# A change to a kernel

A Trainium2 kernel in raw Bass. Each change is traced through the code before it is run; then its result is given, and at the end why.

## The inputs

From the reference program:

~~~python
D_MODEL = 1024
BATCH = 1
SEQ = 256
DEPTH = 2
N_MIXERS = 2
N_GLA_LAYERS = (DEPTH + 1) // 2
N_DIFF_LAYERS = DEPTH // 2
RMS_EPS = 1e-6
GLA_HEADS = 4
GLA_DK = D_MODEL // 2 // GLA_HEADS
GLA_DV = D_MODEL // GLA_HEADS
GLA_GATE_RANK = 16
GLA_TAU = 16.0
GLA_CHUNK = 64
GLA_QK = GLA_HEADS * GLA_DK
GLA_V = GLA_HEADS * GLA_DV
GLA_IN = 2 * GLA_QK + 2 * GLA_V + GLA_GATE_RANK
DIFF_HEADS = D_MODEL // 128
DIFF_DH = 64
DIFF_DV = 2 * DIFF_DH
DIFF_QK = 2 * DIFF_HEADS * DIFF_DH
DIFF_VW = DIFF_HEADS * DIFF_DV
DIFF_IN = 2 * DIFF_QK + DIFF_VW
ROPE_DIMS = DIFF_DH // 4
ROPE_THETA = 500000.0
Q_BLOCK = 128
PEER_HEADS = 8
PEER_NKEYS = 128
PEER_N_EXPERTS = PEER_NKEYS * PEER_NKEYS
PEER_DKEY = 128
PEER_TOPK = 16
PEER_TOKEN_BLOCK = 128
kernel_name = "hybrid_gla_diffattn_peer"
_drawn_inputs = setup_inputs
def setup_inputs(seed: int = 0) -> dict:
    key = jax.random.key(seed)
    ks = jax.random.split(key, 24)
    f32 = jnp.float32
    D = D_MODEL
    def nrm(k, shape, scale):
        return jax.random.normal(k, shape, f32) * scale
    x = jax.random.normal(ks[0], (BATCH, SEQ, D), f32)
    positions = jnp.broadcast_to(jnp.arange(SEQ, dtype=jnp.int32)[None, :], (BATCH, SEQ))
    return {
        "x": x,
        "positions": positions,
        "norm_mix": 1.0 + nrm(ks[1], (DEPTH, D), 0.02),
        "norm_ffn": 1.0 + nrm(ks[2], (DEPTH, D), 0.02),
        "norm_final": 1.0 + nrm(ks[3], (D,), 0.02),
        "gla_w_in": nrm(ks[4], (N_GLA_LAYERS, D, GLA_IN), D ** -0.5),
        "gla_w_gate_up": nrm(ks[5], (N_GLA_LAYERS, GLA_GATE_RANK, GLA_QK), GLA_GATE_RANK ** -0.5),
        "gla_b_gate": nrm(ks[6], (N_GLA_LAYERS, GLA_QK), 0.1),
        "gla_norm": 1.0 + nrm(ks[7], (N_GLA_LAYERS, GLA_HEADS, GLA_DV), 0.02),
        "gla_w_out": nrm(ks[8], (N_GLA_LAYERS, GLA_V, D), GLA_V ** -0.5),
        "diff_w_in": nrm(ks[9], (N_DIFF_LAYERS, D, DIFF_IN), D ** -0.5),
        "diff_lambda_q1": nrm(ks[10], (N_DIFF_LAYERS, DIFF_DH), 0.1),
        "diff_lambda_k1": nrm(ks[11], (N_DIFF_LAYERS, DIFF_DH), 0.1),
        "diff_lambda_q2": nrm(ks[12], (N_DIFF_LAYERS, DIFF_DH), 0.1),
        "diff_lambda_k2": nrm(ks[13], (N_DIFF_LAYERS, DIFF_DH), 0.1),
        "diff_norm": 1.0 + nrm(ks[14], (N_DIFF_LAYERS, DIFF_HEADS, DIFF_DV), 0.02),
        "diff_w_out": nrm(ks[15], (N_DIFF_LAYERS, DIFF_VW, D), DIFF_VW ** -0.5),
        "peer_w_query": nrm(ks[16], (DEPTH, D, PEER_HEADS * 2 * PEER_DKEY), D ** -0.5),
        "peer_sub_keys": nrm(ks[17], (DEPTH, PEER_HEADS, 2, PEER_NKEYS, PEER_DKEY), PEER_DKEY ** -0.5),
        "peer_u": nrm(ks[18], (DEPTH, PEER_N_EXPERTS, D), D ** -0.5),
        "peer_v": nrm(ks[19], (DEPTH, PEER_N_EXPERTS, D), PEER_HEADS ** -0.5),
    }
def setup_inputs(seed=0):
    import zlib
    import numpy as np
    out = dict(_drawn_inputs(seed))
    spreads = {}
    factors = {'norm_final': 3.006, 'diff_lambda_q1': 6.422, 'diff_norm': 3.406}
    for name, (base, spread) in spreads.items():
        noise = np.random.default_rng([zlib.crc32(name.encode()), seed]).standard_normal(out[name].shape)
        drawn = base * np.exp(spread * noise) if base else spread * noise
        out[name] = __import__('jax').numpy.asarray(drawn.astype(out[name].dtype))
    for name, factor in factors.items():
        out[name] = (out[name] * factor).astype(out[name].dtype)
    return out
~~~

## The kernel

This version passes the check below. Parts that the changes do not touch are left out, as marked.

~~~python
import math
from contextlib import ExitStack
import numpy as np
import concourse.bass as bass
from concourse import mybir
P = 128
D = 1024
KD = D // P
SEQ = 256
NT = SEQ // P
EPS = 1e-6
NEG = -3.0e38
# ... lines 13 to 15 left out
DH, DDH, DDV = 8, 64, 128
ROPE, THETA = 16, 500000.0
PH, NK, TOPK = 8, 128, 16
HP = 2 * PH
SLOTS = PH * TOPK
PICKS = NT * SLOTS
NEXP = NK * NK
DIAGS = 8
LIST = 2 * TOPK
LISTS = SLOTS // LIST
TILES = 2 * NT
ROWS = TILES * SLOTS
FILL_NS = 1000
START = (0, 128, 256, 384)
BASE = (134, 262)
FINAL = 434
LANDED = 4
APART = 2
AHEAD = 7
TICKS = ROWS + LANDED + 4
IN_T, IN_STEP, TURN = 5, 0.65, 1.5
# ... lines 37 to 42 stand in the diff
FFN_T = OUT_END[1] + 1
# ... lines 44 to 55 stand in the diff
UNITS = (("q", 0), ("q", 1), ("k", 0), ("k", 1), ("v", 0), ("v", 1), ("r", 0), ("r", 1), ("v", 2), ("out", 0),
         ("out", 1), ("query", 0), ("v", 3), ("scores", 0), ("r", 2), ("r", 3), ("out", 2), ("out", 3), ("query", 1), ("scores", 1), ("query", 2),
# ... lines 58 to 64 stand in the diff
SUM_T = [n + LANDED + SUM_LAG for n in range(ROWS)]
WBLK = KD * 512
A_Q, A_K, A_V, A_R, A_HX, A_KEYT = 24576, 25600, 26624, 28672, 28672, 30720
A_WQ = 8192
A_AT, A_ST, A_KN = (2560, 0), (3072, 512, 1536), 4096
A_QRY, A_SC = 2560, (3072, 3584, 0, 512)
A_HN, A_CAND, A_EQ = 26624, 28672, 29184
A_FIRST = (28928, 29440)
L_GG, L_TS, L_TI, L_TIF, L_BS, L_BP, L_PAF, L_IJ, L_SM, L_END = 0, 256, 320, 384, 448, 480, 512, 576, 640, 644
# ... lines 74 to 86 left out
ROW = 2 * D
# ... lines 88 to 90 left out
def homes():
    home, turn, before, last, used = [], [], [], {}, {}
    for n in range(ROWS):
        if n < len(FIRST):
            at = FIRST[n]
        elif n < SLOTS:
            at = EARLY[(n - len(FIRST)) % len(EARLY)]
        else:
            at = LATE[(n - SLOTS) % len(LATE)]
# ... lines 100 to 106 left out
SUMMED = [n for n in range(ROWS) if n not in ADDED]
# ... lines 108 to 111 left out
def trunk_kernel(nc, x, x_t, gains_t, positions, norm_ffn, norm_final,
# ... lines 113 to 116 left out
    i32, u32 = mybir.dt.int32, mybir.dt.uint32
    ALU, ACT, AX = mybir.AluOpType, mybir.ActivationFunctionType, mybir.AxisListType
    ctx = ExitStack()
    with ctx:
# ... lines 121 to 123 left out
        def S(name):
            if name not in sems:
                sems[name] = ctx.enter_context(nc.semaphore(name))
            return sems[name]
        arena = sb("arena", [P, 32768])
        h = sb("h", [P, NT, D])
        hnT = sb("hnT", [P, NT, KD, P])
        raw = sb("raw", [P, 4, D])
# ... lines 132 to 135 left out
        hrows = sb("hrows", [P, NT, D])
        gains = sb("gains", [P, 60])
        stat = sb("stat", [P, 66])
        gate_up = hrows[0:GRANK, 1, 0:GH * GDK]
        gate_low = hrows[0:GRANK, 1, GH * GDK:GH * GDK + SEQ]
        pos_i = sb("pos_i", [P, NT], i32)
        w_glr = sb("w_glr", [P, KD, GRANK])
        g_e3 = sb("g_e3", [P, D])
        work = sb("work", [P, 8 * D])
# ... lines 145 to 157 left out
        ST_SS, ST_V, ST_Y, ST_T, ST_DEC, ST_Y0 = 0, 8, 16, 24, 32, 64
# ... lines 159 to 163 left out
        def half_block(n, k):
            place = half_at(n)
            if place == "work3":
                return x1(X_KEPT, k * 512, 512) if k < 2 else words[:, D + (k - 2) * 512:D + (k - 1) * 512]
            return ar(place + k * 512, 512)
        def x1(unit, off=0, n=D):
            return work[:, unit * D + off:unit * D + off + n]
# ... lines 171 to 185 left out
        def u_row(n):
            return pair(n)[:, 0:D]
        def v_row(n):
            return pair(n)[:, D:ROW]
# ... lines 190 to 197 left out
        def _(sp):
# ... lines 199 to 208 left out
            sp.dma_start(hrows[:, 1, :], norm_ffn[0].rearrange("(a n) -> a n", a=1).broadcast_to([P, D])
# ... lines 210 to 219 left out
            def load_halves(m, first, w, blocks):
                for j in range(2 * blocks):
                    n = HALVES * m + first + j
                    if n == 0:
                        sp.wait_ge(S("listed"), NT * LISTS)
                    if n % HALVES in KEPT:
                        if m:
                            continue
                        if KEPT[n] in EARLY:
                            sp.wait_ge(S("v_used"), summed_to(max(p for p in range(SLOTS) if HOME[p] == KEPT[n])))
# ... lines 230 to 232 left out
                    if half_at(n) == "work3":
                        for at0, part in ((0, x1(X_KEPT)), (D, words[:, D:2 * D])):
                            sp.dma_start(part, w[j // 2][:, c0 + at0:c0 + at0 + D]
# ... lines 236 to 244 left out
            sp.dma_start(out[0, 0:P, :], ar(A_FINAL, D)).then_inc(S("out_stored"), 16)
            sp.wait_ge(S("out_ready"), 2)
            sp.dma_start(out[0, P:2 * P, 0:512], ar(A_FINAL + D, 512)).then_inc(S("out_stored"), 16)
# ... lines 248 to 250 left out
        def _(pool):
# ... lines 252 to 277 left out
            for n in range(ROWS - APART):
# ... lines 279 to 292 left out
                if n == SLOTS:
# ... lines 294 to 299 left out
                pool.indirect_dma_start(
                    pair(n), None, table,
                    bass.IndirectOffsetOnAxis(ap=places[:, o:o + 1].bitcast(u32), axis=0)
                    ).then_inc(S(f"pair_loaded_{HOME[n]}"), 16)
            half_rows = peer_uv.rearrange("l e (w d) -> (l e w) d", w=2)
            for n in range(ROWS - APART, ROWS):
                pool.wait_ge(S("v_used"), summed_to(BEFORE[n]))
                o = n - (ROWS - APART)
                pool.indirect_dma_start(
                    u_row(n), None, half_rows,
                    bass.IndirectOffsetOnAxis(ap=apart_u[:, o:o + 1].bitcast(u32), axis=0)
                    ).then_inc(S(f"u_loaded{n}"), 16)
            for n in range(ROWS - APART, ROWS):
                o = n - (ROWS - APART)
                pool.indirect_dma_start(
                    v_row(n), None, half_rows,
                    bass.IndirectOffsetOnAxis(ap=apart_v[:, o:o + 1].bitcast(u32), axis=0)
                    ).then_inc(S(f"pair_loaded_{HOME[n]}"), 16)
        @block.tensor
        def _(pe):
# ... lines 320 to 393 left out
            def gla_kv(n):
# ... lines 395 to 402 left out
                for hh in range(GH):
                    o = (2, 0, 0)[n] * BANK + hh * GDV
                    last = nc.tensor.matmul(
                        bank_all[:, o:o + GDV],
                        arena[r0:r0 + GCH, A_KN + (m * GH + hh) * P:A_KN + (m * GH + hh + 1) * P],
                        arena[r0:r0 + GCH, A_V + m * D + hh * GDV:A_V + m * D + (hh + 1) * GDV],
                        start=True, stop=True)
                last.then_inc(S("kv_done"), 1)
            def gla_out(m):
# ... lines 412 to 416 left out
                for hh in range(GH):
                    o = 2 * BANK + hh * GDV
                    nc.tensor.matmul(bank_all[:, o:o + GDV], ar(A_AT[m] + hh * P, P), ar(A_V + m * D + hh * GDV, GDV),
# ... lines 420 to 428 left out
            def o_transposes(m):
# ... lines 430 to 432 left out
                for k in range(KD):
# ... lines 434 to 436 left out
                    last = nc.tensor.transpose(bank_all[:, c:c + P], ar(A_R + m * D + k * P, P), ident[:])
# ... lines 438 to 455 left out
            def query(m, b, beside=None):
# ... lines 457 to 460 left out
                for g in range(4):
                    for k in range(KD):
                        if n in QUERY_T:
                            at(QUERY_T[n] + query_ticks(n) * (KD * g + k + 1) / (4 * KD))
                        last = nc.tensor.matmul(dst[:, g * P:(g + 1) * P], query_block(b)[:, k * 512 + g * P:k * 512 + (g + 1) * P],
                                                ar(A_HN + m * D + k * P, P), start=(k == 0), stop=(k == KD - 1))
# ... lines 467 to 478 left out
            def expert_sum(n):
                tile = n // SLOTS
                if n % SLOTS == 0 and tile >= NT:
# ... lines 482 to 487 left out
                for half in range(2):
                    last = nc.tensor.matmul(bank(2 * (tile % NT) + half),
                                            diags[:, slot * P:(slot + 1) * P],
                                            v_row(n)[:, half * 512:(half + 1) * 512],
                                            start=(n == SUMMED[0] or n % SLOTS == 0), stop=(n % SLOTS == SLOTS - 1))
                    if n == ROWS - 1 and half == 0:
# ... lines 494 to 496 left out
            def at(t):
                nonlocal summed
                while summed < ROWS and SUM_T[summed] < int(t):
                    if summed not in ADDED:
                        expert_sum(summed)
                    summed += 1
# ... lines 503 to 527 left out
            def diff(m, t):
                def scores(n):
                    hh = n % DH
                    if n % DH:
# ... lines 532 to 540 left out
                def attn_transposes(n):
                    pe.wait_ge(S("attn_ready"), n + 1)
                    if n >= 2:
                        pe.wait_ge(S("attnT_ready"), n - 1)
                    for kt in range(m + 1):
                        last = nc.tensor.transpose(bank(2 * m + n % 2)[:, kt * P:(kt + 1) * P],
                                                   x1(X_ATT, n % 2 * 256 + kt * P, P), ident[:])
                    last.then_inc(S("attn_transposed"), 1)
                def outputs(n):
                    hh = n % DH
                    pe.wait_ge(S("attnT_ready"), n + 1)
                    for kt in range(m + 1):
                        last = nc.tensor.matmul(bank_all[:, 4 * BANK + hh * P:4 * BANK + (hh + 1) * P],
                                                x1(X_ATT, 512 + n % 2 * 256 + kt * P, P),
                                                ar(A_DV + kt * D + hh * DDV, DDV),
# ... lines 556 to 570 stand in the diff
                pe.wait_ge(S("mix_rows"), m + 1)
                if m == 0:
                    pe.wait_ge(S("scores_out"), 4 * NT)
                turn(x1(X_HX), 4, "mix_turned")
                at(t + IN_T)
                pe.wait_ge(S("mix_T"), m + 1)
                for b in range(6):
                    if b == 4:
# ... lines 579 to 581 left out
                    if b > 3:
                        pe.wait_ge(S("in1_evicted"), 6 * m + b - 1)
                    block1(t + IN_END[b] - KD * IN_STEP, bank((6, 7, 4, 5, 4, 5)[b]))
                at(t + IN_END[5])
                pe.wait_ge(S("rope_ready"), 2 * m + 2)
                pe.wait_ge(S("q_T"), m + 1)
                turn(x1(X_K), 6, "k_turned")
                at(t + ATT_T)
# ... lines 590 to 595 stand in the diff
                at(t + OUT_T + 1)
                pe.wait_ge(S("o1_T"), m + 1)
                for b in range(2):
                    block1(t + OUT_END[b] - KD * IN_STEP, bank(4 + b))
                gain_rows(G_FFN + KD, 6, "gains_spread")
                at(t + FFN_T + 3)
                pe.wait_ge(S("ffn1_rows"), m + 1)
                turn(hrows[:, m, :], 6, "ffn1_turned")
# ... lines 604 to 682 left out
            at(QUERY_T[2])
# ... lines 684 to 691 left out
            at(QUERY_T[7] + QUERY_TICKS + 2)
# ... lines 693 to 699 left out
        def _(act):
# ... lines 701 to 706 left out
            def root(n, width):
                act.wait_ge(S("mean_ready"), n)
                A(stat[:, ST_T:ST_T + width], stat[:, ST_V:ST_V + width], ACT.Sqrt).then_inc(S("root_ready"), 1)
            def hx_rows():
                act.preload_act_table(ACT.Sqrt)
                act.wait_ge(S("x0_loaded"), 16)
                A(raw[:, 0, :], h[:, 0, :], ACT.Square, accum_out=stat[:, ST_SS:ST_SS + 1]
                  ).then_inc(S("squares_summed"), 1)
                root(1, NT)
# ... lines 716 to 741 left out
            def first_scores_out(half):
                if half == 0:
                    act.wait_ge(S("scale_ready"), 3)
# ... lines 745 to 769 left out
            def squared(m):
                return ar(A_HN + D, D) if m else spare[:, 0:D]
            def o_squares(m):
                act.wait_ge(S("gla_o_done"), m + 1)
                for hh in range(GH):
                    last = A(squared(m)[:, hh * GDV:(hh + 1) * GDV],
                             bank_all[:, 2 * BANK + hh * GDV:2 * BANK + (hh + 1) * GDV], ACT.Square,
                             accum_out=stat[:, ST_SS + hh:ST_SS + hh + 1])
                last.then_inc(S("o_squares"), 1)
            def o_root(m):
                act.preload_act_table(ACT.Sqrt)
                root(2 + 2 * m, GH)
# ... lines 782 to 787 left out
            def squares2(m):
                act.wait_ge(S("out_out"), 2 * m + 2)
                A(squared(m), h[:, m, :], ACT.Square, accum_out=stat[:, ST_SS:ST_SS + 1]
                  ).then_inc(S("squares_summed"), 1)
                root(3 + 2 * m, 1)
# ... lines 793 to 798 left out
            def hn2_turned(half):
                act.wait_ge(S("hn2_transposed"), half + 1)
                A(ar(A_HN + D + half * 512, 512), bank(2 + half), ACT.Copy).then_inc(S("hn2T_ready"), 1)
# ... lines 802 to 829 left out
            def at(t):
                nonlocal ticks, acted, raised
                while ticks < int(t):
                    while raised < TILES * LISTS and needed_at(raised) <= ticks:
                        gate_exps(raised)
                        raised += 1
                    while acted < ROWS and acted + LANDED <= ticks:
                        expert_weight(acted)
                        acted += 1
                    ticks += 1
            def evicted(dst, src, done, scale=1.0):
                A(dst, src, ACT.Copy, scale=scale).then_inc(S(done), 1)
            def gained1(turned, m, b, gain, done):
                act.wait_ge(S(turned), m + 1)
                for k in range(KD):
# ... lines 845 to 854 stand in the diff
                if n >= 2:
                    act.wait_ge(S("attn_ready"), n - 1)
                for half in range(2):
                    last = A(x1(X_P, n % 2 * 512 + half * 256, w), x1(X_S, n % 2 * 512 + half * 256, w), ACT.Exp,
                             bias=stat[:, 52 + (n % 2) * 2 + half:53 + (n % 2) * 2 + half],
                             accum_out=stat[:, 56 + (n % 2) * 2 + half:57 + (n % 2) * 2 + half])
# ... lines 861 to 888 stand in the diff
                    at(t + IN_END[b])
                    act.wait_ge(S("half_used"), 24 * m + 2 * (b + 1))
                    evicted(x1((X_Q, X_K)[b // 2], b % 2 * 512, 512) if b < 4 else ar(A_DV + m * D + b % 2 * 512, 512),
                            bank((6, 7, 4, 5, 4, 5)[b]), "in1_evicted", DDH ** -0.5 if b < 2 else 1.0)
                    if b == 4:
                        act.wait_ge(S("q_turned"), m + 1)
                        evicted(x1(X_QT), bank(6, 2), "q_T")
                act.wait_ge(S("k_turned"), m + 1)
# ... lines 897 to 907 stand in the diff
                for b in range(4):
                    at(t + Q_END[b])
                    act.wait_ge(S("half_used"), 24 * m + 16 + 2 * (b + 1))
                    evicted(x1(X_QRY, b * 512, 512), bank(4 + b), "qry1_evicted")
                    at(t + Q_END[b] + (2 if b < 3 else 1))
                    act.wait_ge(S("scores1_done"), 4 * m + b + 1)
                    evicted(x1(X_SC, b * 512, 512), bank(4 + b), "sc1_evicted")
            def rows_copied():
# ... lines 916 to 960 left out
            at(QUERY_T[1] + query_ticks(1))
            query_out(1)
            scores_out(1)
            at(QUERY_T[2] + query_ticks(2))
# ... lines 965 to 968 left out
            for n in range(3, 4 * NT):
                at(QUERY_T[n] + 4)
                scores_out(n - 1)
                at(QUERY_T[n] + query_ticks(n))
                query_out(n)
            at(QUERY_T[7] + QUERY_TICKS + 2)
            scores_out(4 * NT - 1)
            for m in range(NT):
                layer1(m)
# ... lines 978 to 984 stand in the diff
            act.wait_ge(S("h_updated"), 7)
            A(x1(X_HX, 0, 512), h[:, 1, 0:512], ACT.Square, accum_out=stat[:, ST_SS:ST_SS + 1]
              ).then_inc(S("squares_summed"), 1)
            act.wait_ge(S("h_updated"), 8)
            A(x1(X_HX, 512, 512), h[:, 1, 512:1024], ACT.Square, accum_out=stat[:, ST_SS + 1:ST_SS + 2]
              ).then_inc(S("squares_summed"), 1)
            root(13, 1)
            act.wait_ge(S("last_gained"), 1)
            act.wait_ge(S("scale_ready"), 13)
            A(ar(A_FINAL + D + 512, 512), x1(X_K, 0, 512), ACT.Copy, scale=stat[:, ST_Y:ST_Y + 1]
              ).then_inc(S("last_scaled"), 1)
            act.wait_ge(S("last_scaled"), 1)
            act.dma_start(out[0, P:2 * P, 512:1024], ar(A_FINAL + D + 512, 512)).then_inc(S("last_stored"), 16)
        @block.vector
        def _(dve):
            V = nc.vector
            chain = 0
            def link(ins):
                nonlocal chain
                chain += 1
                ins.then_inc(S("dve_chain"), 1)
                dve.wait_ge(S("dve_chain"), chain)
            def rsqrt(ss, v, y, t, n, width, roots):
                V.tensor_scalar(stat[:, v:v + n], stat[:, ss:ss + n], 1.0 / width, EPS, ALU.mult, ALU.add
                                ).then_inc(S("mean_ready"), 1)
                dve.wait_ge(S("mean_ready"), roots)
                dve.wait_ge(S("root_ready"), roots)
                link(V.reciprocal(stat[:, y:y + n], stat[:, t:t + n]))
                link(V.scalar_tensor_tensor(out=stat[:, t:t + n], in0=stat[:, y:y + n], scalar=-0.5,
                                            in1=stat[:, y:y + n], op0=ALU.mult, op1=ALU.mult))
# ... lines 1015 to 1020 stand in the diff
                dve.wait_ge(S("x1_loaded"), 16)
                link(V.tensor_tensor_reduce(out=raw[:, 1, :], in0=h[:, 1, :], in1=h[:, 1, :], scale=1.0,
                                            scalar=0.0, op0=ALU.mult, op1=ALU.add,
                                            accum_out=stat[:, ST_SS + 1:ST_SS + 2]))
                dve.wait_ge(S("squares_summed"), 1)
                rsqrt(ST_SS, ST_V, ST_Y, ST_T, NT, D, 1)
                dve.wait_ge(S("ident_ready"), 1)
                for m in range(NT):
                    V.tensor_scalar(ar(A_HX + m * P, P), ident[:], stat[:, ST_Y + m:ST_Y + m + 1], None, ALU.mult
# ... lines 1030 to 1040 left out
            def gla_z():
                dve.wait_ge(S("gate_done"), 1)
                for hh in range(GH):
                    last = V.tensor_scalar(g_z[:, hh * SEQ:(hh + 1) * SEQ], bank_all[:, hh * SEQ:(hh + 1) * SEQ],
                                           gains[:, G_BG + hh:G_BG + hh + 1], None, ALU.add)
                last.then_inc(S("z_ready"), 1)
            def gla_ones():
                link(V.memset(g_ones, 1.0))
                link(V.memset(chunked(g_ones)[:, :, 0], 0.0))
            def gla_scan():
                dve.wait_ge(S("z_ready"), 1)
                dve.wait_ge(S("ln_ready"), 1)
                link(V.scalar_tensor_tensor(out=g_z, in0=g_z, scalar=0.0, in1=g_t, op0=ALU.min, op1=ALU.subtract))
                link(V.tensor_tensor_scan(g_cum, g_ones, g_z, 0.0, ALU.mult, ALU.add))
# ... lines 1055 to 1069 left out
            def gla_causal():
                for m in range(NT):
                    link(V.memset(ar(A_AT[m], GH * P), 0.0))
                dve.wait_ge(S("const"), 3)
                for m in range(NT):
                    dve.wait_ge(S("aT_done"), m + 1)
                    for hh in range(GH):
                        last = V.copy_predicated(ar(A_AT[m] + hh * P, P), causalT[:].bitcast(i32),
                                                 bank_all[:, (m * GH + hh) * P:(m * GH + hh + 1) * P])
                    last.then_inc(S("aT_ready"), 1)
            def gla_state(n):
# ... lines 1081 to 1085 left out
                for hh in range(GH):
                    last = V.scalar_tensor_tensor(
                        out=ar(A_ST[n] + hh * GDV, GDV), in0=ar(A_ST[n - 1] + hh * GDV, GDV),
                        scalar=stat[:, ST_DEC + hh * NCH + n:ST_DEC + hh * NCH + n + 1],
                        in1=bank_all[:, hh * GDV:(hh + 1) * GDV], op0=ALU.mult, op1=ALU.add)
                last.then_inc(S("states_ready"), 1)
            def o_rows(m):
                dve.wait_ge(S("o_squares"), m + 1)
                rsqrt(ST_SS, ST_V, ST_Y, ST_T, GH, GDV, 2 + 2 * m)
                for hh in range(GH):
                    o = ar(A_R + m * D + hh * GDV, GDV)
                    if hh % 2 == 0:
                        dve.wait_ge(S("r_out"), 2 * m + hh // 2 + 1)
                    last = V.scalar_tensor_tensor(
                        out=o, in0=bank_all[:, 2 * BANK + hh * GDV:2 * BANK + (hh + 1) * GDV],
                        scalar=stat[:, ST_Y + hh:ST_Y + hh + 1], in1=o, op0=ALU.mult, op1=ALU.mult)
# ... lines 1102 to 1109 left out
            def add_out(m, half):
# ... lines 1111 to 1113 left out
                V.tensor_tensor(hs, hs, bank(unit_bank("out", n)), ALU.add).then_inc(S("out_out"), 1)
            def hn2_rows(m):
                y = ST_Y if m else ST_Y0
                dve.wait_ge(S("squares_summed"), 2 + m)
                rsqrt(ST_SS, ST_V, y, ST_T, 1, D, 3 + 2 * m)
# ... lines 1119 to 1129 left out
            inv = [float(np.float32(THETA) ** np.float32(-i / ROPE)) for i in range(0, ROPE, 2)]
            two_pi = 2 * math.pi
            c1 = 6.28125
            c2 = float(np.float32(np.round((two_pi - c1) * 2 ** 20) / 2 ** 20))
            c3 = float(np.float32(two_pi - c1 - c2))
# ... lines 1135 to 1137 left out
            def angles():
                dve.wait_ge(S("pos_loaded"), 16)
                link(V.tensor_copy(early[:, posf:posf + NT], pos_i[:]))
# ... lines 1141 to 1143 left out
                link(last)
            def reduced(s):
                r, k, a = rt[:, 16 * s:16 * s + 16], early[:, kk + 16 * s:kk + 16 * s + 16], early[:, ang:ang + 16]
                link(V.tensor_scalar(k, a, 1 / two_pi, 0.25 * s, ALU.mult, ALU.add))
                link(V.tensor_scalar(k, k, magic, None, ALU.add))
                link(V.tensor_scalar(k, k, magic, None, ALU.subtract))
                link(V.scalar_tensor_tensor(out=r, in0=k, scalar=-c1, in1=a, op0=ALU.mult, op1=ALU.add))
                link(V.scalar_tensor_tensor(out=r, in0=k, scalar=-c2, in1=r, op0=ALU.mult, op1=ALU.add))
                link(V.scalar_tensor_tensor(out=r, in0=k, scalar=-c3, in1=r, op0=ALU.mult, op1=ALU.add))
                link(V.tensor_scalar(r, r, math.pi / 2 * s, 3.1415925, ALU.add, ALU.min))
                link(V.tensor_scalar(r, r, -3.1415925, None, ALU.max))
                if s:
                    V.memset(rt[:, 32:64], 0.0).then_inc(S("angles_ready"), 1)
            def lam_dots():
                dve.wait_ge(S("lam_loaded"), 64)
                for s in range(2):
                    link(V.tensor_tensor_reduce(out=early[:, 512:576], in0=early[:, 256 + 128 * s:320 + 128 * s],
                                                in1=early[:, 320 + 128 * s:384 + 128 * s], scale=1.0, scalar=0.0,
                                                op0=ALU.mult, op1=ALU.add, accum_out=stat[:, 48 + s:49 + s]))
                V.memset(stat[:, 60:61], 0.0).then_inc(S("lam_dots"), 1)
            def minus_lambda():
                dve.wait_ge(S("lam_exps"), 1)
                link(V.tensor_tensor(stat[:, 61:62], stat[:, 50:51], stat[:, 51:52], ALU.subtract))
                link(V.tensor_scalar(stat[:, 61:62], stat[:, 61:62], lam_init, -1.0, ALU.add, ALU.mult))
            def rope(src, m):
# ... lines 1169 to 1176 left out
                link(V.tensor_tensor(t[3], a, cs(0), ALU.mult))
                V.tensor_tensor(a, t[0], t[1], ALU.subtract)
                V.tensor_tensor(b, t[2], t[3], ALU.add).then_inc(S("rope_ready"), 1)
            def diff(m, t):
                w, first = (m + 1) * P, m * DH
                def mask_and_max(n):
# ... lines 1183 to 1191 left out
                    V.tensor_tensor(s2[:, :, m * P:w], p2[:, :, m * P:w], mask, ALU.add
# ... lines 1193 to 1196 left out
                def combined(n):
                    bf = n % 2
                    dve.wait_ge(S("exp_ready"), n + 1)
                    if n > first:
                        dve.wait_ge(S("attn_ready"), n)
                    link(V.reciprocal(stat[:, 62:64], stat[:, 56 + 2 * bf:58 + 2 * bf]))
                    link(V.tensor_tensor(stat[:, 63:64], stat[:, 63:64], stat[:, 61:62], ALU.mult))
                    second = x1(X_P, bf * 512 + 256, w)
                    link(V.tensor_scalar(second, second, stat[:, 63:64], None, ALU.mult))
                    if n >= 2:
                        dve.wait_ge(S("attn_transposed"), n - 1)
# ... lines 1208 to 1223 stand in the diff
                                           stat[:, ST_Y + hh:ST_Y + hh + 1], 1.0 - lam_init, ALU.mult, ALU.mult)
                last.then_inc(S("o1_rows"), 1)
            def mix_rows(m):
                t = BASE[m]
                at(t + 2 * m)
# ... lines 1229 to 1235 stand in the diff
                at(BASE[m] + IN_END[2 * s + 1] + 1)
                dve.wait_ge(S("in1_evicted"), 6 * m + 2 * s + 2)
                rope((X_Q, X_K)[s], m)
# ... lines 1239 to 1244 stand in the diff
                    hs = h[:, m, b * 512:(b + 1) * 512]
# ... lines 1246 to 1252 stand in the diff
                                       ).then_inc(S("ffn1_rows"), 1)
            steps = 0
            def step(ins):
                nonlocal steps
                steps += 1
                ins.then_inc(S("search_step"), 1)
            def ordered():
                dve.wait_ge(S("search_step"), steps)
            def dot(n):
                if n < ROWS - APART:
                    wait_landed(dve, n)
                else:
                    dve.wait_ge(S(f"u_loaded{n}"), 16)
                o = n % PICKS
                normed = hrows[:, o // SLOTS, :]
                if n >= ROWS - SLOTS:
                    dve.wait_ge(S("rows_copied"), 1)
                    normed = bank(6, 2)
                V.tensor_tensor_reduce(out=u_row(n), in0=u_row(n), in1=normed, scale=1.0,
                                       scalar=0.0, op0=ALU.mult, op1=ALU.add, accum_out=dots[:, o:o + 1]
                                       ).then_inc(S("u_dotted"), 1)
            def added(n):
                if added_to(n) > 1:
                    dve.wait_ge(S("v_added"), added_to(n) - 1)
                dve.wait_ge(S("weighted"), n + 1)
                o = n % PICKS
                V.scalar_tensor_tensor(out=h[:, 0, :], in0=v_row(n), scalar=weights[:, o:o + 1], in1=h[:, 0, :],
                                       op0=ALU.mult, op1=ALU.add).then_inc(S("v_added"), 1)
            ticks = settled = 0
            def at(t):
                nonlocal ticks, settled
                while ticks < int(t):
                    if 0 <= ticks - LANDED < ROWS:
                        dot(ticks - LANDED)
                    if ticks == ADD_T[0]:
                        add_out(1, 0)
                    if ticks == ADD_T[1]:
                        add_out(1, 1)
                    if ticks == HN2_T:
                        hn2_rows(1)
                    for n in ADDED:
                        if SUM_T[n] == ticks:
                            added(n)
                    while settled < TILES * LISTS and max(needed_at(settled) + GATE_LAG, SETTLE_FIRST) <= ticks:
                        settle(settled)
                        settled += 1
                    ticks += 1
            def tops(off, half):
                return ls(off, 4 * TOPK).rearrange("p (h q k) -> p h q k", h=2, q=2)[:, :, half, :]
            def search(tile, b):
                t = SEARCH[tile * LISTS + b]
                at(t)
                first = tile % NT * SLOTS + b * LIST
# ... lines 1306 to 1311 left out
                def two_rounds(n, ns, src, top, idx):
                    for r in range(2):
                        for kind in range(3 if r == 0 else 2):
                            for j in range(n):
# ... lines 1316 to 1321 left out
                                if j == n - 1:
                                    step(last)
                            used(n * ns)
                            ordered()
                if tile < NT:
                    dve.wait_ge(S("scores_out"), tile * LISTS + b + 1)
                    sc, cand, e = scores_of(b), ar(A_CAND, 2 * 256), ar(A_EQ, 2 * 256)
                else:
                    dve.wait_ge(S("sc1_evicted"), tile * LISTS - 7 + b)
                    sc, cand, e = x1(X_SC, 4 * b * NK, 4 * NK), x1(X_CAND, 0, 2 * 256), x1(X_CAND, 512, 2 * 256)
                ts, ti, tif = L_TS, L_TI, L_TIF
                two_rounds(4, 260, lambda j: sc[:, j * NK:(j + 1) * NK],
                           lambda j, r: ls(ts + j * TOPK + 8 * r, 8),
                           lambda j, r: ls(ti + j * TOPK + 8 * r, 8).bitcast(u32))
                step(V.tensor_copy(ls(tif, 4 * TOPK), ls(ti, 4 * TOPK).bitcast(u32)))
                s1 = tops(L_TS, 0).unsqueeze(3).broadcast_to([P, 2, TOPK, TOPK])
                s2 = tops(L_TS, 1).unsqueeze(2).broadcast_to([P, 2, TOPK, TOPK])
                step(V.tensor_tensor(cand.rearrange("p (h a b) -> p h a b", h=2, a=TOPK), s1, s2, ALU.add))
                used(800)
                ordered()
                bs, bp, gg = L_BS, L_BP, L_GG + first
                two_rounds(2, 410, lambda j: cand[:, j * 256:(j + 1) * 256],
                           lambda j, r: ls(bs + j * TOPK + 8 * r, 8),
                           lambda j, r: ls(bp + j * TOPK + 8 * r, 8).bitcast(u32))
# ... lines 1346 to 1350 left out
                pu = ls(bp, LIST).bitcast(u32)
                V.tensor_scalar(ls(pa, LIST).bitcast(u32), pu, 4, None, ALU.logical_shift_right)
                step(V.tensor_scalar(ls(pa + LIST, LIST).bitcast(u32), pu, 15, None, ALU.bitwise_and))
                used(600)
                ordered()
                step(V.tensor_copy(ls(paf, 2 * LIST), ls(pa, 2 * LIST).bitcast(u32)))
                e3 = e.rearrange("p (s k) -> p s k", k=TOPK)
                e4 = e.rearrange("p (h s k) -> p h s k", h=2, s=TOPK)
                for half in range(2):
                    ordered()
                    step(V.tensor_tensor(e3, ls(paf + half * LIST, LIST).unsqueeze(2).broadcast_to([P, LIST, TOPK]),
# ... lines 1362 to 1364 left out
                    step(V.tensor_tensor(e4, e4, tops(L_TIF, half).unsqueeze(2).broadcast_to([P, 2, TOPK, TOPK]),
# ... lines 1366 to 1368 left out
                    step(V.tensor_reduce(ls(ij + half * LIST, LIST), e3, AX.X, ALU.add))
                    used(600)
                ordered()
                step(V.tensor_scalar(ls(ij, LIST), ls(ij, LIST), float(NK), float(tile // NT * NEXP), ALU.mult, ALU.add))
                ordered()
                if first + LIST == PICKS and tile == TILES - 1:
                    step(V.tensor_tensor(twice, ls(ij + LIST - APART, APART), ls(ij + 2 * LIST - APART, APART), ALU.add))
                    ordered()
                    step(V.tensor_scalar(apart_u.bitcast(i32), twice, 2.0, 0.0, ALU.mult, ALU.add))
                    step(V.tensor_scalar(apart_v.bitcast(i32), twice, 2.0, 1.0, ALU.mult, ALU.add))
                    ordered()
                V.tensor_tensor(places[:, first:first + LIST].bitcast(i32), ls(ij, LIST), ls(ij + LIST, LIST),
                                ALU.add).then_inc(S("listed"), 1)
            def first_search(j):
# ... lines 1383 to 1385 left out
                def two_rounds(row, src, top, idx):
                    for r in range(2):
                        for kind in range(3 if r == 0 else 2):
                            for i in row:
                                t8, i8 = ls(top + i * TOPK + 8 * r, 8), ls(idx + i * TOPK + 8 * r, 8).bitcast(u32)
# ... lines 1391 to 1396 left out
                            step(last)
# ... lines 1398 to 1400 left out
                step(V.tensor_copy(ls(tif, 2 * TOPK), ls(L_TI + 2 * j * TOPK, 2 * TOPK).bitcast(u32)))
                step(V.tensor_tensor(cand.rearrange("p (a b) -> p a b", a=TOPK),
                                     ls(ts, TOPK).unsqueeze(2).broadcast_to([P, TOPK, TOPK]),
                                     ls(ts + TOPK, TOPK).unsqueeze(1).broadcast_to([P, TOPK, TOPK]), ALU.add))
# ... lines 1405 to 1411 left out
                pu = ls(bp, TOPK).bitcast(u32)
                V.tensor_scalar(ls(L_PA, TOPK).bitcast(u32), pu, 4, None, ALU.logical_shift_right)
                step(V.tensor_scalar(ls(L_PA + TOPK, TOPK).bitcast(u32), pu, 15, None, ALU.bitwise_and))
                ordered()
                step(V.tensor_copy(ls(L_PAF, 2 * TOPK), ls(L_PA, 2 * TOPK).bitcast(u32)))
# ... lines 1417 to 1419 left out
                step(V.tensor_tensor(e3, ls(L_PAF, 2 * TOPK).unsqueeze(2).broadcast_to([P, 2 * TOPK, TOPK]),
                                     iota[:].unsqueeze(1).broadcast_to([P, 2 * TOPK, TOPK]), ALU.is_equal))
                ordered()
                step(V.tensor_tensor(e4, e4, ls(tif, 2 * TOPK).rearrange("p (q k) -> p q k", q=2).unsqueeze(2)
                                     .broadcast_to([P, 2, TOPK, TOPK]), ALU.mult))
                ordered()
                step(V.tensor_reduce(ls(L_IJ, 2 * TOPK), e3, AX.X, ALU.add))
                ordered()
                step(V.tensor_scalar(ls(L_IJ, TOPK), ls(L_IJ, TOPK), float(NK), 0.0, ALU.mult, ALU.add))
                ordered()
                V.tensor_tensor(places[:, c:c + TOPK].bitcast(i32), ls(L_IJ, TOPK), ls(L_IJ + TOPK, TOPK),
                                ALU.add).then_inc(S(("first_listed", "listed")[j]), 1)
            def settle(n):
# ... lines 1433 to 1435 left out
                step(V.tensor_reduce(ls(sm, 2), g3, AX.X, ALU.add))
                ordered()
                step(V.reciprocal(ls(sm + 2, 2), ls(sm, 2)))
# ... lines 1439 to 1441 left out
            def add_experts(tile):
                m = tile % NT
                dve.wait_ge(S("v_used"), summed_to((tile + 1) * SLOTS - 1))
                if tile == 0 and ADDED:
                    dve.wait_ge(S("v_added"), len(ADDED))
                for half in range(2):
                    hs = h[:, m, half * 512:(half + 1) * 512]
                    V.tensor_tensor(hs, hs, bank(2 * m + half), ALU.add).then_inc(S("h_updated"), 1)
            def final(m):
                add_experts(NT + m)
                dve.wait_ge(S("squares_summed"), 8 + m)
                rsqrt(ST_SS, ST_V, ST_Y, ST_T, 1, D, 12 + m)
                dve.wait_ge(S("gains_spread"), NT + 1)
                V.scalar_tensor_tensor(out=ar(A_FINAL + m * D, D), in0=h[:, m, :], scalar=stat[:, ST_Y:ST_Y + 1],
                                       in1=bank(4, 2), op0=ALU.mult, op1=ALU.mult).then_inc(S("out_ready"), 1)
            def final_rows():
                dve.wait_ge(S("half_summed"), 1)
                V.tensor_tensor(h[:, 1, 0:512], h[:, 1, 0:512], bank(2), ALU.add).then_inc(S("h_updated"), 1)
                dve.wait_ge(S("v_used"), summed_to(ROWS - 1))
                V.tensor_tensor(h[:, 1, 512:1024], h[:, 1, 512:1024], bank(3), ALU.add).then_inc(S("h_updated"), 1)
# ... lines 1462 to 1466 left out
                link(V.tensor_tensor(stat[:, ST_SS:ST_SS + 1], stat[:, ST_SS:ST_SS + 1], stat[:, ST_SS + 1:ST_SS + 2], ALU.add))
                rsqrt(ST_SS, ST_V, ST_Y, ST_T, 1, D, 13)
                V.scalar_tensor_tensor(out=ar(A_FINAL + D, 512), in0=h[:, 1, 0:512],
                                       scalar=stat[:, ST_Y:ST_Y + 1], in1=bank(4),
# ... lines 1471 to 1517 left out
            for b in range(LISTS):
# ... lines 1519 to 1527 left out
_OUTS = [((1, SEQ, D), "float32")]
# ... lines 1529 to 1559 left out
~~~

## The check

Each version is built for the chip and then run in the instruction-level simulator with its race detector on. The run must end, and the outputs must be finite and agree with the reference within bounds. A version can fail by a data race, a semaphore race, a deadlock, NaN or inf, wrong values, a read of memory that it has not written, or a refusal by the build. The simulator fills memory that was never written with NaN and refuses most reads of bytes that still belong to an earlier tile.

## Change 1, to the kernel above

~~~diff
--- before.py
+++ after.py
@@ -37,6 +37,7 @@
 HEAD = 3
 IN_END = [IN_T + KD * IN_STEP * (b + 1) + (TURN if b > 3 else 0) for b in range(6)]
 ATT_T = IN_END[5] + TURN
+LAG = (1, 2)
 NORM_O = ATT_T + (DH + 1) * HEAD + 1
 OUT_T = NORM_O + 3
 OUT_END = [OUT_T + 1 + KD * IN_STEP * (b + 1) for b in range(2)]
@@ -44,12 +45,13 @@
 Q_T, Q_STEP = FFN_T + 4.5, 0.3
 Q_END = [Q_T + 4 * KD * Q_STEP * (b + 1) for b in range(4)]
 SEARCH_T, PAIR_T = Q_END[0] + 3, 16
-SEARCH = [0, 17, 34, 52, 66, 84, 100, 112] + [t + SEARCH_T + PAIR_T * b for t in BASE for b in range(LISTS)]
+SEARCH = [0, 17, 39, 54, 70, 86, 101, 113] + [t + SEARCH_T + PAIR_T * b for t in BASE for b in range(LISTS)]
+SEARCH[12:] = [t + HEAD for t in SEARCH[12:]]
 SEARCH[10], SEARCH[11] = BASE[1] + 2, BASE[1] + IN_END[1] + 2
 GATE_LAG, SETTLE_FIRST = 4, 5
 FIVE_T = 13
 ADD_T, HN2_T = (8, 13), 15
-QUERY_T, QUERY_TICKS = {1: 11, 2: 20, 3: 28, 4: 42, 5: 57, 6: 74, 7: 90}, 14
+QUERY_T, QUERY_TICKS = {1: 13, 2: 20, 3: 34, 4: 49, 5: 64, 6: 80, 7: 96}, 14
 TURN2_T = 24
 EARLY_T = 6
 O_BANK = (6, 2)
@@ -58,7 +60,7 @@
          ("query", 3), ("scores", 2), ("query", 4), ("scores", 3), ("query", 5), ("scores", 4),
          ("query", 6), ("scores", 5), ("query", 7), ("scores", 6), ("scores", 7))
 def query_ticks(n):
-    return 4 if n <= 2 else QUERY_TICKS
+    return 4 if n == 1 else QUERY_TICKS
 def needed_at(n):
     return START[n // LISTS] + n % LISTS * LIST
 SUM_LAG = 2
@@ -556,15 +558,16 @@
                                                 start=(kt == 0), stop=(kt == m))
                     last.then_inc(S("diff_o_done"), 1)
                 first = m * DH
-                for k in range(DH + 2):
+                lag = LAG[m]
+                for k in range(DH + lag + 1):
                     at(t + HEAD * k)
                     if k < DH:
                         scores(first + k)
-                    if k >= 2:
-                        outputs(first + k - 2)
+                    if k > lag:
+                        outputs(first + k - lag - 1)
                     at(t + HEAD * k + 1)
-                    if 1 <= k <= DH:
-                        attn_transposes(first + k - 1)
+                    if 0 <= k - lag < DH:
+                        attn_transposes(first + k - lag)
             def layer1(m):
                 t = BASE[m]
                 at(t + 3)
@@ -590,6 +593,7 @@
                 pe.wait_ge(S("in1_evicted"), 6 * m + 6)
                 pe.wait_ge(S("k_T"), m + 1)
                 diff(m, t + ATT_T)
+                t += HEAD * m
                 at(t + OUT_T)
                 pe.wait_ge(S("o1_rows"), m + 1)
                 turn(x1(X_O), 6, "o1_turned")
@@ -845,10 +849,9 @@
                     last = A(x1(X_T, k * P, P), bank_all[:, b * BANK + k * P:b * BANK + (k + 1) * P], ACT.Copy,
                              scale=gains[:, gain + k:gain + k + 1])
                 last.then_inc(S(done), 1)
-            def squares1(n, m):
+            def squares1(m):
                 A(x1(X_HX), h[:, m, :], ACT.Square, accum_out=stat[:, ST_SS:ST_SS + 1]
                   ).then_inc(S("squares_summed"), 1)
-                root(n, 1)
             def exps(n, m):
                 w = (m + 1) * P
                 act.wait_ge(S("max_ready"), n + 1)
@@ -861,28 +864,29 @@
                 last.then_inc(S("exp_ready"), 1)
             def diff(m, t):
                 w, first = (m + 1) * P, m * DH
-                for k in range(DH + 1):
+                lag = LAG[m]
+                for k in range(DH + lag):
                     at(t + HEAD * k + 2)
-                    if k < DH:
-                        exps(first + k, m)
-                    if k > 0:
-                        n = first + k - 1
+                    if k < DH and k % lag == lag - 1:
+                        for n in range(first + k - lag + 1, first + k + 1):
+                            exps(n, m)
+                    if k >= lag:
+                        n = first + k - lag
                         act.wait_ge(S("attn_transposed"), n + 1)
-                        if k > 2:
+                        if k > lag + 1:
                             act.wait_ge(S("diff_o_done"), n - 1)
                         evicted(x1(X_ATT, 512 + n % 2 * 256, w), bank(2 * m + n % 2)[:, 0:w], "attnT_ready")
-                at(t + HEAD * (DH + 1) + 1)
+                at(t + HEAD * (DH + lag) + 1)
                 act.wait_ge(S("diff_o_done"), first + DH)
                 for hh in range(DH):
                     last = A(x1(X_SQ, hh * DDV, DDV), bank_all[:, 4 * BANK + hh * DDV:4 * BANK + (hh + 1) * DDV],
                              ACT.Square, accum_out=stat[:, ST_SS + hh:ST_SS + hh + 1])
                 last.then_inc(S("o1_squares"), 1)
-                root(7 + 3 * m, DH)
             def layer1(m):
                 t = BASE[m]
                 at(t + 2 * m)
                 act.wait_ge(S("h_updated"), 2 * (m + 1))
-                squares1(6 + 3 * m, m)
+                squares1(m)
                 at(t + 3)
                 gained1("mix_turned", m, 4, G_MIX + KD, "mix_T")
                 for b in range(6):
@@ -897,11 +901,12 @@
                 A(ar(A_KT, DH * SEQ).rearrange("p (h k) -> p h k", k=SEQ)[:, :, m * P:(m + 1) * P],
                   bank(6, 2).rearrange("p (h k) -> p h k", k=P), ACT.Copy).then_inc(S("k_T"), 1)
                 diff(m, t + ATT_T)
+                t += HEAD * m
                 at(t + OUT_T)
                 gained1("o1_turned", m, 6, G_DIFF, "o1_T")
                 at(t + FFN_T)
                 act.wait_ge(S("out1_added"), 2 * (m + 1))
-                squares1(8 + 3 * m, m)
+                squares1(m)
                 at(t + FFN_T + 3)
                 act.wait_ge(S("ffn1_turned"), m + 1)
                 evicted(x1(X_T), bank(6, 2), "ffn1_T")
@@ -978,7 +983,8 @@
             rows_copied()
             at(FINAL)
             act.wait_ge(S("h_updated"), 6)
-            squares1(12, 0)
+            squares1(0)
+            root(12, 1)
             act.preload_act_table(ACT.Gelu)
             at(TICKS)
             act.preload_act_table(ACT.Sqrt)
@@ -1015,6 +1021,26 @@
                 link(V.tensor_tensor(stat[:, t:t + n], stat[:, t:t + n], stat[:, v:v + n], ALU.mult))
                 V.scalar_tensor_tensor(out=stat[:, y:y + n], in0=stat[:, t:t + n], scalar=1.5,
                                        in1=stat[:, y:y + n], op0=ALU.add, op1=ALU.mult).then_inc(S("scale_ready"), 1)
+                dve.wait_ge(S("scale_ready"), roots)
+            def rsqrt_alone(ss, v, y, t, n, width, roots):
+                whole = stat[:, t:t + n].bitcast(i32)
+                V.tensor_scalar(stat[:, v:v + n], stat[:, ss:ss + n], 1.0 / width, EPS, ALU.mult, ALU.add
+                                ).then_inc(S("mean_ready"), 1)
+                dve.wait_ge(S("mean_ready"), roots)
+                link(V.tensor_scalar(stat[:, t:t + n].bitcast(u32), stat[:, v:v + n].bitcast(u32), 1, None,
+                                     ALU.logical_shift_right))
+                V.tensor_scalar(stat[:, y:y + n].bitcast(i32), whole, -1.0, float(0x5f3759df), ALU.mult, ALU.add
+                                ).then_inc(S("root_ready"), 1)
+                dve.wait_ge(S("root_ready"), roots)
+                for step in range(3):
+                    link(V.scalar_tensor_tensor(out=stat[:, t:t + n], in0=stat[:, y:y + n], scalar=-0.5,
+                                                in1=stat[:, y:y + n], op0=ALU.mult, op1=ALU.mult))
+                    link(V.tensor_tensor(stat[:, t:t + n], stat[:, t:t + n], stat[:, v:v + n], ALU.mult))
+                    last = V.scalar_tensor_tensor(out=stat[:, y:y + n], in0=stat[:, t:t + n], scalar=1.5,
+                                                  in1=stat[:, y:y + n], op0=ALU.add, op1=ALU.mult)
+                    if step < 2:
+                        link(last)
+                last.then_inc(S("scale_ready"), 1)
                 dve.wait_ge(S("scale_ready"), roots)
             def hx_rows():
                 link(V.memset(ar(A_HX + NT * P, P), 1.0))
@@ -1208,16 +1234,17 @@
                     V.scalar_tensor_tensor(out=x1(X_ATT, bf * 256, w), in0=x1(X_P, bf * 512, w), scalar=stat[:, 62:63],
                                            in1=second, op0=ALU.mult, op1=ALU.add
                                            ).then_inc(S("attn_ready"), 1)
-                for k in range(DH + 1):
+                lag = LAG[m]
+                for k in range(DH + lag):
                     at(t + HEAD * k)
-                    if k > 0:
-                        combined(first + k - 1)
+                    if k >= lag:
+                        combined(first + k - lag)
                     at(t + HEAD * k + 1)
                     if k < DH:
                         mask_and_max(first + k)
-                at(t + HEAD * (DH + 1) + 2)
+                at(t + HEAD * (DH + lag) + 2)
                 dve.wait_ge(S("o1_squares"), m + 1)
-                rsqrt(ST_SS, ST_V, ST_Y, ST_T, DH, DDV, 7 + 3 * m)
+                rsqrt_alone(ST_SS, ST_V, ST_Y, ST_T, DH, DDV, 7 + 3 * m)
                 for hh in range(DH):
                     last = V.tensor_scalar(x1(X_O, hh * DDV, DDV),
                                            bank_all[:, 4 * BANK + hh * DDV:4 * BANK + (hh + 1) * DDV],
@@ -1229,7 +1256,7 @@
                 add_experts(m)
                 at(t + 1)
                 dve.wait_ge(S("squares_summed"), 4 + 2 * m)
-                rsqrt(ST_SS, ST_V, ST_Y, ST_T, 1, D, 6 + 3 * m)
+                rsqrt_alone(ST_SS, ST_V, ST_Y, ST_T, 1, D, 6 + 3 * m)
                 V.tensor_scalar(x1(X_HX), h[:, m, :], stat[:, ST_Y:ST_Y + 1], None, ALU.mult
                                 ).then_inc(S("mix_rows"), 1)
             def turned(m, s):
@@ -1239,6 +1266,7 @@
             def attended(m):
                 t = BASE[m]
                 diff(m, t + ATT_T)
+                t += HEAD * m
                 for b in range(2):
                     at(t + OUT_END[b])
                     dve.wait_ge(S("half_used"), 24 * m + 14 + 2 * b)
@@ -1246,7 +1274,7 @@
                     V.tensor_tensor(hs, hs, bank(4 + b), ALU.add).then_inc(S("out1_added"), 1)
                 at(t + FFN_T + 1)
                 dve.wait_ge(S("squares_summed"), 5 + 2 * m)
-                rsqrt(ST_SS, ST_V, ST_Y, ST_T, 1, D, 8 + 3 * m)
+                rsqrt_alone(ST_SS, ST_V, ST_Y, ST_T, 1, D, 8 + 3 * m)
                 dve.wait_ge(S("gains_spread"), m + 1)
                 V.scalar_tensor_tensor(out=hrows[:, m, :], in0=h[:, m, :], scalar=stat[:, ST_Y:ST_Y + 1],
                                        in1=bank(6, 2), op0=ALU.mult, op1=ALU.mult
~~~

### Trace

**Step 1. Inventory of the hunks.**
- Constants: `LAG = (1, 2)` is new. `SEARCH` entries move, and `SEARCH[12:]` gains `HEAD` = 3. `QUERY_T` is retimed.
- `query_ticks(2)` goes from 4 to 14.
- PE `diff`: the trip count becomes `DH + lag + 1`, with outputs and transposes delayed by `lag`. `t += HEAD * m` follows it in `layer1`.
- ACT: `squares1` and `diff` lose their `root` calls. Exps run in pairs for m = 1, and evictions lag. `t += HEAD * m` follows `diff`. `root(12, 1)` is now called explicitly.
- DVE: new `rsqrt_alone` on `stat`, with `mean_ready`, `root_ready`, `scale_ready`. `combined` lags, and `attended` gains `t += HEAD * m`.

**Step 2. SEARCH and QUERY_T.** Is a score evicted before its search? ACT runs `scores_out(n - 1)` at `QUERY_T[n] + 4`: 38, 53, 68, 84, 100, and the last at 112. The searches sit at 39, 54, 70, 86, 101, 113. Query 1 ends at 17 and search 1 starts at 17. Row 64 is dotted at tick 68, row 96 at 100, row 128 at 132, and their searches start at 39, 54 and 70. Each list is thus early enough. DVE runs `hn2_rows(1)` at tick 15 and needs ACT's `squares2(1)`. The only gaps for that call are before line 960 or in 965 to 968. The later gap would already have blocked the old code, because ACT's `at(24)` weighs rows whose dots follow DVE tick 15. It therefore precedes the moved `at(17)`. Bank and unit lines for query 2 are left out.

**Step 3. PE, ACT and DVE in `diff`, m = 0.** With lag 1, `k > 1`, `0 <= k - 1 < 8`, `k % 1 == 0` and `k > 2` give the old schedule exactly.

**Step 4. `diff`, m = 1, first = 8, lag = 2.**
- DVE: k=0 mask 8; k=1 mask 9; k=2 combined 8, mask 10; k=3 combined 9, mask 11; the last is k=9, combined 15.
- ACT: k=1 exps 8, 9; k=2 evict 8; k=3 exps 10, 11, evict 9; k=7 exps 14, 15; k=9 evict 15.
- PE: k=2 scores 10, transposes 8; k=3 scores 11, outputs 8, transposes 9; k=9 transposes 15; k=10 outputs 15.

Can paired exps overwrite `X_P` or the sums too soon? Exps 10 waits `attn_ready` 9 (combined 8, DVE k=2) and exps 11 waits 10 (combined 9, DVE k=3). Both precede or share the trip whose mask is needed, so no cycle forms. Mask 10 rewrites `X_S` slot 0 after combined 8 waited `exp_ready` 9. Evict 10 (k=4) rewrites `X_ATT` slot 0 after `diff_o_done` 9, which outputs 8 gives at PE k=3. Transposes 10 wait for `attnT_ready` 9, the eviction of head 8. The scores bank wait lies under `if n % DH:`, mostly left out, and covers heads 9 and 10 alike.

**Step 5. Removed `root` calls.** They made ACT wait for `mean_ready`. Can ACT now overwrite `ST_SS` before DVE reads it? The next write after the mix squares waits for `diff_o_done`, which depends on `mix_rows`. The ffn squares wait for `out1_added`, issued after the head norm. The next tile's wait for `h_updated` 4, given after DVE waited `scale_ready`. All three are ordered.

**Step 6. Counts.** `root_ready` gets 1 to 5 from ACT and 6 to 11 from DVE. ACT's twelfth increment follows `mean_ready` 12, which DVE gives after waiting for 11. The two incrementing engines are ordered by those waits.

**Step 7. `rsqrt_alone` values.** The u32 shift works on raw bits, as the Trainium skill's page on DVE scalar operands and raw-bit mode states for logical shifts. The int32 multiply-add is fp32, so magic minus half is off by about 64 units, roughly 1e-5 relative. Three Newton steps absorb both that and the 3.4 % seed error. `mean_ready`, `link`, `root_ready` and `scale_ready` order each dependent step. Columns 0-31 suffice for n = 8. The loop variable `step` is local.

**Step 8. The shift of tile 1 by 3 ticks.** What does ACT have to finish by a fixed tick? `IN_END[5]` = 5 + 31.2 + 1.5 = 37.7; `ATT_T` = 39.2; `NORM_O` = 67.2; `OUT_T` = 70.2; `OUT_END[1]` = 81.6; `FFN_T` = 82.6; `Q_T` = 87.1; `Q_END[3]` = 87.1 + 38.4 = 125.5.

The old last call in `layer1(1)` was `at(262 + 125.5 + 1)`, int 388. Its loop `while acted < ROWS and acted + LANDED <= ticks` runs with ticks up to 387, so the last row is 383.

With `t` = 265, `at(t + Q_END[3])` is int 390, ticks up to 389, so ACT runs `expert_weight(384)` and `expert_weight(385)` inside `layer1(1)`. The following call, int 391, adds row 386.

**Step 9. What row 384 needs.** In `dot(n)`, `if n >= ROWS - SLOTS:` has 512 − 128 = 384, and then `dve.wait_ge(S("rows_copied"), 1)` with `normed = bank(6, 2)`. DVE reaches dot 384 at tick 388. Who increments `rows_copied`? ACT's `rows_copied()` is called after the whole `for m in range(NT): layer1(m)` loop. It cannot come earlier, because banks 6 and 7 still receive query and score blocks 2 and 3, evicted from `bank(4 + b)` in that same `layer1(1)`.

The body of `expert_weight` is left out, but it turns `dots[:, o]` of row n into its weight, so it must wait for dot 384. That gives a ring: ACT at tick 388 waits for dot 384; DVE waits for `rows_copied`; ACT issues that only after leaving `layer1(1)`.

**Step 10. Can DVE get around it?** `dot` is called in order from `at`, with no alternative operand for row 384. `BASE`, `START`, `LANDED` and `FINAL` are unchanged, so the tick of dot 384 did not move by 3 to match. The old margin was exactly zero (383 against 384), which fits the special `(2 if b < 3 else 1)`.

**Step 11. Remaining places.** Tile 3's searches at 364.7, 380.7, 396.7 and 412.7 precede needs at 384, 416, 448 and 480. Banks 2 and 3 are free of `diff` long before sum 384 at tick 390.

**Step 12. Weighing.** The lagged attention and the standalone root close. The three-tick shift puts ACT's weights of rows 384 and 385 ahead of `rows_copied()`, a circular wait fixed by program order on every schedule. The part not printed is the wait in `expert_weight`. The forecast is a deadlock between ACT and DVE near tick 388.

Verdict before the run: it deadlocks (chance of passing: 12 in 100).

### Result

The version deadlocked.

~~~text
DeadlockException: Deadlock detected!
simulate(): machine quiescent with 15 timeline(s) still parked — deadlock:
  Core 0: DVE waits for ACT, ACT waits for DVE.
  Core 0: DVE is stuck at I-12691 (CustomDveAnt, kernel.py:1299): rows_copied (Sem250) is 0 and must be >= 1. ACT I-9177 (Activation, kernel.py:923) would add 1, but comes 18 instructions after I-9148, where ACT is stuck.
  Core 0: ACT is stu
~~~

## Trying a fix

Steps 8 and 9 found this ring: DVE waits at `rows_copied` for row 384; ACT I-9177 would supply it, 18 instructions past stuck I-9148. ACT's own wait is cut. The repair must end tile 1's query ticks before row 384, on PE and ACT together; `Q_STEP` does both.

~~~diff
--- before.py
+++ after.py
@@ -43,5 +43,5 @@
 OUT_END = [OUT_T + 1 + KD * IN_STEP * (b + 1) for b in range(2)]
 FFN_T = OUT_END[1] + 1
-Q_T, Q_STEP = FFN_T + 4.5, 0.3
+Q_T, Q_STEP = FFN_T + 4.5, 0.275
 Q_END = [Q_T + 4 * KD * Q_STEP * (b + 1) for b in range(4)]
 SEARCH_T, PAIR_T = Q_END[0] + 3, 16
~~~

`Q_END[3]` becomes 122.3, so ACT's last call in `layer1(1)` is `at(388)` and stops at row 383. Offsets PE likely takes from `Q_END[3]` also end no later than in the passing kernel. `SEARCH_T` follows `Q_END[0]`, keeping the one tick between the first eviction and its search. Tile 0's query blocks are repaced too, and PE's left-out query lines or a fault hidden behind the ring could still fail, but a pass is more likely. Chance of passing: 72 in 100.

The patched version passed the check.

The run confirms that the patch cures the ring, though not on a chip, where it was not run. "The repair must end tile 1's query ticks before row 384" is too strong: `normed = hrows[:, o // SLOTS, :]` might serve rows 384 to 386 without the wait, if nothing in the left-out lines has overwritten `hrows` by then. PE's share of the new pace was inferred from left-out lines. It gives up the 0.3 step in both tiles: a query block gets 8.8 ticks instead of 9.6.

## Why change 1 failed

The deciding rule comes from the code: each engine's waits stand in its program order, so a signal that ACT gives after `layer1(1)` cannot serve a wait that `layer1(1)` itself depends on. Before the change, ACT's last call in `layer1(1)` stopped at row 383, one short of the first row that needs `rows_copied`; `t += HEAD * m` moved its last two calls past row 384. The Trainium skill names an unsatisfiable set of semaphore waits as a cause of hangs, so a chip would hang too (not run).

The trace in hindsight. The trace's forecast was right. Steps 8 and 9 decided it, and their numbers hold when recounted: `Q_END[3]` is 125.5, the calls are int 390 and 391, and dot 384 falls on tick 388.

Step 9 inferred the wait in the left-out `expert_weight`. The message settles that ACT and DVE wait on each other, DVE at `rows_copied`; the semaphore at which ACT is stuck is cut off, so that it is the dot of row 384 remains inferred from the tick counts. Step 2 placed `squares2(1)` by inference, and step 4 left the scores-bank wait open. The first run reached row 384's wait without stopping at either, and the patched version ran to the end and passed.

To carry over. When a phase of one engine's tick schedule is delayed, recount the last row its `at` calls process before each later signal in that program, and compare it with the first row for which the other engine waits on that signal.
